# A change to a kernel

A Trainium2 kernel in Tile. Each change is traced through the code before it is run; then its result is given, and at the end why.

## The inputs

From the reference program:

~~~python
D_MODEL = 1024
BATCH = 1
SEQ = 1024
DEPTH = 2
GRID_W = 64
CTX_LEN = 256
HD = 64
D_A = D_MODEL // 2
D_B = D_MODEL - D_A
H_A = D_A // (2 * HD)
H_B = D_B // HD
QBLK = 128
WIN_R = 8
WIN_C = 16
ROPE_THETA = 10000.0
D_RNN = D_MODEL
N_RG_BLOCKS = 8
RG_BW = D_RNN // N_RG_BLOCKS
RG_C = 8.0
CONV_RNN = 4
D_FF = ((8 * D_MODEL // 3 + 127) // 128) * 128
CONV_FFN = 3
N_EVEN = (DEPTH + 1) // 2
N_ODD = DEPTH // 2
DEEPNORM_ALPHA = (2 * DEPTH) ** 0.25
DEEPNORM_BETA = (8 * DEPTH) ** -0.25
NORM_EPS = 1e-5
kernel_name = 'hybrid_diffattn_natten_rglru_dit'
_drawn_inputs = setup_inputs
def setup_inputs(seed: int = 0) -> dict:
    key = jax.random.key(seed)
    keys = list(jax.random.split(key, 40))
    f32 = jnp.float32
    def nrm(shape, scale):
        return jax.random.normal(keys.pop(), shape, f32) * scale
    u = jax.random.uniform(keys.pop(), (N_ODD, 2, D_RNN), f32, 0.81, 0.998)
    s = u ** (1.0 / RG_C)
    beta = DEEPNORM_BETA
    return {
        'x': nrm((BATCH, SEQ, D_MODEL), 1.0),
        'c': nrm((BATCH, D_MODEL), 1.0),
        'ctx': nrm((BATCH, CTX_LEN, D_MODEL), 1.0),
        'c_ctx': nrm((D_MODEL,), 1.0),
        'ada_w': nrm((DEPTH, D_MODEL, 6 * D_MODEL), 0.5 * D_MODEL ** -0.5),
        'ada_b': nrm((DEPTH, 6 * D_MODEL), 0.01),
        'ln1_g': 1.0 + nrm((DEPTH, D_MODEL), 0.02),
        'ln1_b': nrm((DEPTH, D_MODEL), 0.02),
        'ln2_g': 1.0 + nrm((DEPTH, D_MODEL), 0.02),
        'ln2_b': nrm((DEPTH, D_MODEL), 0.02),
        'ffn_w_up': nrm((DEPTH, D_MODEL, 2 * D_FF), D_MODEL ** -0.5),
        'ffn_conv_w': nrm((DEPTH, CONV_FFN, 2 * D_FF), CONV_FFN ** -0.5),
        'ffn_conv_b': nrm((DEPTH, 2 * D_FF), 0.01),
        'ffn_w_down': nrm((DEPTH, D_FF, D_MODEL), beta * D_FF ** -0.5),
        'att_w_in': nrm((N_EVEN, D_MODEL, 3 * (D_A + D_B)), D_MODEL ** -0.5),
        'att_w_out': nrm((N_EVEN, D_A + D_B, D_MODEL), beta * (D_A + D_B) ** -0.5),
        'diff_lq1': nrm((N_EVEN, HD), 0.1),
        'diff_lk1': nrm((N_EVEN, HD), 0.1),
        'diff_lq2': nrm((N_EVEN, HD), 0.1),
        'diff_lk2': nrm((N_EVEN, HD), 0.1),
        'diff_subln_g': 1.0 + nrm((N_EVEN, 2 * HD), 0.02),
        'na_rpb': nrm((N_EVEN, H_B, 2 * WIN_R - 1, 2 * WIN_C - 1), 0.02),
        'rnn_w_in': nrm((N_ODD, D_MODEL, 2 * D_RNN), D_MODEL ** -0.5),
        'rnn_conv_w': nrm((N_ODD, CONV_RNN, D_RNN), CONV_RNN ** -0.5),
        'rnn_conv_b': nrm((N_ODD, D_RNN), 0.01),
        'rg_a_param': jnp.log(s) - jnp.log1p(-s),
        'rg_wa': nrm((N_ODD, 2, N_RG_BLOCKS, RG_BW, RG_BW), RG_BW ** -0.5),
        'rg_ba': nrm((N_ODD, 2, N_RG_BLOCKS, RG_BW), 0.01),
        'rg_wx': nrm((N_ODD, 2, N_RG_BLOCKS, RG_BW, RG_BW), RG_BW ** -0.5),
        'rg_bx': nrm((N_ODD, 2, N_RG_BLOCKS, RG_BW), 0.01),
        'rnn_w_out': nrm((N_ODD, D_RNN, D_MODEL), beta * D_RNN ** -0.5),
    }
def setup_inputs(seed=0):
    import zlib
    import numpy as np
    out = dict(_drawn_inputs(seed))
    spreads = {}
    factors = {'ctx': 3.754,
     'ada_b': 5.01,
     'ffn_conv_b': 34.593,
     'diff_lq1': 8.0,
     'diff_lk1': 8.0,
     'diff_lq2': 8.0,
     'diff_lk2': 8.0,
     'diff_subln_g': 52.436,
     'na_rpb': 64.0,
     'rnn_conv_b': 8.0,
     'rg_ba': 64.0,
     'rg_bx': 64.0}
    for name, (base, spread) in spreads.items():
        noise = np.random.default_rng([zlib.crc32(name.encode()), seed]).standard_normal(out[name].shape)
        drawn = base * np.exp(spread * noise) if base else spread * noise
        out[name] = jnp.asarray(drawn.astype(out[name].dtype))
    for name, factor in factors.items():
        out[name] = (out[name] * factor).astype(out[name].dtype)
    return out
~~~

## The kernel

This version passes the check below. Parts that the changes do not touch are left out, as marked.

~~~python
import itertools
from contextlib import ExitStack
import numpy as np
import concourse.bass as bass
import concourse.tile as tile
from concourse import mybir
F32 = mybir.dt.float32
F32R = mybir.dt.float32r
AF = mybir.ActivationFunctionType
ALU = mybir.AluOpType
AX = mybir.AxisListType
PSUM = bass.MemoryType.PSUM
DRAM = bass.MemoryType.DRAM
P = 128
D = 1024
KD = D // P
TL = 1024
TC = 256
T = TL + TC
NT = T // P
NTL = TL // P
GW = 64
DFF = 2816
KF = DFF // P
HF = KF // 2
ALPHA = float(np.float32((2 * 2) ** 0.25))
EPS = 1e-5
LAM0 = 0.8 - 0.6
NEG = -1e30
CHUNKS = ((0, 512), (512, 512), (1024, 256))
LCHUNKS = CHUNKS[:2]
KEEP = 2
KEEP_LAST = 3
FINISH = "VVVVMMDD"
C_LN = 0
C_FC = C_LN + 64
C_RC = C_FC + 352
C_RG = C_RC + 40
C_END = C_RG + 48
class Kernel:
    def __init__(self, nc, tc, es, a):
        self.nc, self.tc, self.a, self.es = nc, tc, a, es
        self.turns = {}
        self.pe_key = self.ld_key = None
        self.rooms = 0
        self.cast = None
        self.ahead = {}
# ... lines 48 to 50 left out
        d = es.enter_context(tc.tile_pool(name="dram", bufs=1, space=DRAM))
        self.qk_s = [d.tile([2, P, T], F32, name=f"qk_s{i}", tag=f"qk_s{i}") for i in range(16)]
        self.v_s = d.tile([NT, P, D], F32, name="v_s", tag="v_s")
        self.att_s = d.tile([KD, P, T], F32, name="att_s", tag="att_s")
        self.g_s = d.tile([KF, P, T], F32, name="g_s", tag="g_s")
        self.tw_s = d.tile([2, HF, 2, P, D], F32, name="tw_s", tag="tw_s")
        self.sa_s = d.tile([2, HF, 2, P, TL], F32, name="sa_s", tag="sa_s")
        self.x_s = [d.tile([NT, P, D], F32, name=f"x_s{i}", tag=f"x_s{i}") for i in range(3)]
        self.gate_s = d.tile([2, 2, KD, 2, P], F32, name="gate_s", tag="gate_s")
        self.r_s = d.tile([KD, P, TL], F32, name="r_s", tag="r_s")
    def pool(self, es, name, bufs, space=bass.MemoryType.SB, **kw):
        return es.enter_context(self.tc.tile_pool(name=name, bufs=bufs, space=space,
                                                  reuse_waits="tile", **kw))
    def ld(self, out, in_):
        i = self.nc.sync.dma_start(out=out, in_=in_)
        if self.ld_key:
            self.in_turn(self.ld_key, i)
        return i
    def st(self, out, in_):
        return self.nc.sync.dma_start(out=out, in_=in_)
    def in_turn(self, key, first, last=None):
        if key in self.turns:
            self.after(first, self.turns[key])
        self.turns[key] = last or first
    def after(self, ins, prev):
        self.tc.add_manual_dep(ins.ins, prev.ins.name, mybir.DependencyInfo(
            mybir.DependencyClass.NoSync, mybir.DependencyReason.DATA), reason="order")
    def split(self, raw, h, l, sub=None):
        self.cast = self.nc.scalar.copy(h, raw)
        return (sub or self.nc.vector).tensor_sub(l, raw, h.bitcast(F32))
    def load_split(self, pool, src, shape, tag, rbufs, bufs, sub=None, cast=None):
        raw = pool.tile(shape, F32, name=tag + "r", tag=tag + "r", bufs=rbufs)
        h = pool.tile(shape, F32R, name=tag + "h", tag=tag + "q", bufs=bufs)
        l = pool.tile(shape, F32R, name=tag + "l", tag=tag + "q", bufs=bufs)
        self.ld(raw, src)
        if cast is None:
            self.split(raw, h, l, sub)
        else:
            cast.tensor_copy(h, raw)
            sub.tensor_sub(l, raw, h.bitcast(F32))
        return h, l
    def weight(self, src, shape=(P, KD, P), sub=None, cast=None):
        return self.load_split(self.ring, src, list(shape), "w", 3, 6, sub or self.nc.gpsimd, cast)
    def mm3(self, out, a, b, first=True, last=True, **kw):
        mm = self.nc.tensor.matmul
        i = mm(out, a[0], b[0], start=first, stop=False, **kw)
        mm(out, a[0], b[1], start=False, stop=False, **kw)
        j = mm(out, a[1], b[0], start=False, stop=last, **kw)
        if self.pe_key:
            self.in_turn(self.pe_key, i, j)
    def bcast_row(self, tile_, row):
        self.ld(tile_, row.to_broadcast([P, row.shape[-1]]))
    def setup(self):
        nc, c, a = self.nc, self.const, self.a
        craw = c.tile([P, KD, 2], F32, name="craw")
        self.ld(craw, a["cc"])
        cs = c.tile([P, KD, 2], F32, name="cs")
        nc.scalar.activation(cs, craw, AF.Silu)
        self.s4 = c.tile([P, KD, 4], F32R, name="s4")
        nc.scalar.copy(self.s4[:, :, 0:2], cs)
        nc.vector.tensor_sub(self.s4[:, :, 2:4], cs, self.s4[:, :, 0:2].bitcast(F32))
        self.sel = c.tile([5, 2], F32, name="sel")
        self.ld(self.sel, a["sel"])
        self.ident = c.tile([P, P], F32, name="ident")
        self.cv = c.tile([P, C_END], F32, name="cv")
        self.mhalf = c.tile([P, 1], F32, name="mhalf")
        nc.gpsimd.memset(self.mhalf, -0.5)
        self.modc = [c.tile([P, 6, KD, 2], F32, name=f"modc{l}") for l in range(2)]
        self.modA = [c.tile([P, KD, 2], F32, name=f"modA{i}") for i in range(3)]
        self.modB = [c.tile([P, KD, 2], F32, name=f"modB{i}") for i in range(3)]
    def setup2(self, tmp):
# ... lines 122 to 124 left out
        lq = tmp.tile([P, 4, 64], F32, name="lq")
        self.ld(lq, a["lqk"].unsqueeze(0).to_broadcast([P, 4, 64]))
        self.gv = c.tile([P, 1], F32, name="gv")
        self.ld(self.gv, a["subln"])
        nc.vector.tensor_scalar_mul(self.gv, self.gv, 1.0 - LAM0)
        lp = tmp.tile([P, 2, 64], F32, name="lp")
        ls = c.tile([P, 2], F32, name="ls")
        self.nlam = c.tile([P, 1], F32, name="nlam")
# ... lines 133 to 137 left out
    def lnv(self, l, which):
        return self.cv[:, C_LN + (l * 4 + which) * 8:C_LN + (l * 4 + which) * 8 + 8]
    def fold(self, i, l_ln, ln, l_mod, sh, sc, n=2):
        nc = self.nc
        g = self.lnv(l_ln, ln).unsqueeze(2).to_broadcast([P, KD, n])
        b = self.lnv(l_ln, ln + 1).unsqueeze(2).to_broadcast([P, KD, n])
        m = self.modc[l_mod]
        A, B = self.modA[i][:, :, :n], self.modB[i][:, :, :n]
        nc.vector.tensor_mul(A, m[:, sc, :, :n], g)
        nc.vector.tensor_mul(B, m[:, sc, :, :n], b)
        nc.vector.tensor_add(B, B, m[:, sh, :, :n])
    def ada(self, pool, jobs, b, apart=False):
        nc = self.nc
        nr = max(2 if l == 0 or part < 2 else 1 for l, part in jobs)
        rows = pool.tile([P, nr, D], F32, name="c_rows")
        self.ld(rows, self.a["c_rows"][:nr].unsqueeze(0).to_broadcast([P, nr, D]))
        nc.scalar.activation(rows, rows, AF.Silu)
        bias = pool.tile([P, 2, 6, KD], F32, name="ada_b")
        self.ld(bias, self.a["ada_b"])
        have = []
        def turned(l, part, k):
            w = self.ring.tile([P, D], F32, name="wr", tag="wr")
            self.ld(w, self.a["ada_w"][l, part, k])
            return w
        for l, part in jobs:
            n = 2 if l == 0 or part < 2 else 1
            assert n <= nr
            sums = pool.tile([P, KD, 2], F32, name="sums", tag="sums", bufs=2)
            for k in range(KD):
                w = have.pop(0) if have else turned(l, part, k)
                if apart:
                    at = jobs.index((l, part)) * KD + k + 1
                    if at < len(jobs) * KD:
                        have.append(turned(*jobs[at // KD], at % KD))
                    if k % 2:
                        yield
                for s in range(n):
                    out = w if s == n - 1 else self.banks(b, w=D)
                    nc.vector.scalar_tensor_tensor(out, w, 1.0, rows[:, s], op0=ALU.mult, op1=ALU.mult,
                                                   accum_out=sums[:, k, s:s + 1])
                if k < KD - 1:
                    yield
            nc.vector.scalar_tensor_tensor(
                self.modc[l][:, part, :, :n], sums[:, :, :n], 1.0 if part in (1, 4) else 0.0,
                bias[:, l, part].unsqueeze(2).to_broadcast([P, KD, n]), op0=ALU.add, op1=ALU.add)
            if part in (2, 5):
                row = (pool.tile([KD, 2, P], F32, name="row", tag="row") if n == 2 else
                       self.ln.tile([P, 512], F32, name="m", tag="m", bufs=2)[:KD, :2 * P].rearrange(
                           "k (s c) -> k s c", s=2))
                ps = self.bank()[:KD, :n * P]
                for s in range(n):
                    nc.tensor.transpose(ps[:, s * P:(s + 1) * P], self.modc[l][:, part, :, s], self.ident)
                nc.scalar.copy(row[:, :n], ps.rearrange("k (s c) -> k s c", s=n))
                self.st(self.gate_s[l, part // 3, :, :n], row[:, :n])
            yield
    def rows_to_channels(self, pool, ps, bias, dsts):
        nc = self.nc
        rows = pool.tile([5, 512], F32, name="ada_rows", tag="ada_rows", bufs=2)
# ... lines 196 to 204 left out
        for i, (dst, part) in enumerate(dsts):
# ... lines 206 to 210 left out
    def alloc_h(self, es, **kw):
        pool = self.pool(es, "h", 1, **kw)
        self.hh = pool.tile([P, KD, T], F32R, name="hh")
        self.hl = pool.tile([P, KD, T], F32R, name="hl")
    def alloc_q(self, es, ctx):
        pool = self.pool(es, "hq", 1, side="right")
        two = lambda name, w=(KD // 2, 512): tuple(pool.tile([P, *w], F32R, name=name + i) for i in "hl")
        self.q = {n: two(n) for n in ("b11", "b21", "b22")}
        self.hc = two("hc", (KD, TC)) if ctx else None
        self.room4 = self.pool(es, "b12", 1, side="right")
        tiles = [self.room4.tile([P, 2, 512], F32R, name="b12", tag=f"b12{k}") for k in range(KD // 2)]
        self.q["b12"] = tuple([t[:, i] for t in tiles] for i in range(2))
        raw = None if ctx else self.pool(es, "raw", 1, side="right")
        self.raw = None if ctx else [raw.tile([P, 2, 512], F32, name="raw", tag=f"raw{k}")
                                     for k in range(KD // 2)]
    def modulate_q(self, ys, t0, fold):
# ... lines 227 to 229 left out
        A, B = self.modA[fold], self.modB[fold]
        for k in range(KD):
# ... lines 232 to 234 left out
            m = (self.raw[k][:, half, c0:c0 + n] if self.raw and k < KD // 2 else
                 self.ln.tile([P, 512], F32, name="m", tag="m", bufs=2)[:, :n])
# ... lines 237 to 243 left out
    def part(self, n, k):
        return tuple(x[k] if isinstance(x, list) else x[:, k] for x in self.q[n])
    def sums(self, es):
        K = range(KD // 2)
        add, sub = self.nc.vector.tensor_add, self.nc.vector.tensor_sub
        pool = self.pool(es, "hq1", 1)
        tiles = {(n, k): pool.tile([P, 2, 512], F32R, name=n, tag=f"{n}{k}")
# ... lines 251 to 255 left out
        tmp = lambda: pool.tile([P, 512], F32, name="tq", tag="tq", bufs=2)
        def plus(t, x, n, k, first, second):
            h, l = (i.bitcast(F32) for i in self.part(n, k))
            first(t, x, h)
            second(t, t, l)
        def minus(n1, n2, k):
            t = tmp()
            if self.raw and n1 == "b12":
                sub(t, self.raw[k][:, 1], self.raw[k][:, 0])
                return t
            h, l = (i.bitcast(F32) for i in self.part(n1, k))
            if self.raw and n2 == "b12":
                sub(t, h, self.raw[k][:, 1])
            else:
                plus(t, h, n2, k, sub, sub)
            add(t, t, l)
            return t
# ... lines 273 to 284 left out
        for k in K:
            t = minus("b21", "t2", k)
            tiles["t4", k] = self.room4.tile([P, 2, 512], F32R, name="t4", tag=f"b12{k}")
# ... lines 288 to 292 left out
    def down_sums(self, pool, l, n, part=slice(None), gap=0):
        sub = self.nc.vector.tensor_sub
        todo = [(k, c) for k in range(HF) for c in range(0, 512, n)][part]
        have = []
        def fetch():
            k, c = todo.pop(0)
            view = lambda ap: ap.rearrange("p (h c) -> p h c", h=2)[:, :, c:c + n]
            if gap:
                xy = (pool or self.ring).tile([P, 2, 2, n], F32, name="tw", tag="room" if pool else "wr")
                x, y = xy[:, 0], xy[:, 1]
            else:
                x, y = (pool.tile([P, 2, n], F32, name="tw", tag=f"tw{i}", bufs=2) for i in range(2))
            self.ld(x, view(self.a["w_dn"][l, k]))
            self.ld(y, view(self.a["w_dn"][l, HF + k]))
            have.append((k, view, x, y))
        fetch()
        yield
        while have:
            for _ in range(gap - 1):
                yield
            k, view, x, y = have.pop(0)
            if not gap and todo:
                fetch()
                yield
            w11, w12, w21, w22 = x[:, 0], x[:, 1], y[:, 0], y[:, 1]
            sub(w11, w12, w11)
            sub(w12, w22, w12)
            self.st(view(self.tw_s[l, k, 0]), x)
            yield
            sub(w22, w22, w11)
            sub(w21, w21, w22)
            self.st(view(self.tw_s[l, k, 1]), y)
            yield
            if gap and todo:
                fetch()
                yield
    def block(self, out, w, c0, cn, more=()):
        more = iter(more)
        for k in range(KD):
            self.mm3(out, (w[0][:, k], w[1][:, k]),
                     (self.hh[:, k, c0:c0 + cn], self.hl[:, k, c0:c0 + cn]), k == 0, k == KD - 1)
            next(more, None)
    def qkv(self, esa):
        nc, a = self.nc, self.a
        with ExitStack() as es:
# ... lines 338 to 341 left out
            with ExitStack() as es1:
                vp = self.pool(es1, "vproj", 1)
                wv = []
                def w_v(half, k):
                    raw = self.ring.tile([P, 512], F32, name="wvr", tag="wr")
                    h = vp.tile([P, 512], F32R, name="wvh", tag=f"wvh{k}")
                    lo = vp.tile([P, 512], F32R, name="wvl", tag=f"wvl{k}")
                    self.ld(raw, a["w_v"][half, k])
                    self.split(raw, h, lo, nc.vector if half else nc.gpsimd)
                    wv.append((h, lo))
                def v_part(half, t, ps, ks):
                    sl = slice(t * P, (t + 1) * P)
                    for k in ks:
                        self.mm3(ps, (hh[:, k, sl], hl[:, k, sl]), wv[8 * half + k], k == 0,
                                 k == KD - 1)
                    if k == KD - 1:
                        v = vp.tile([P, 512], F32, name="v", tag="v", bufs=2)
                        nc.scalar.copy(v, ps)
                        self.st(self.v_s[t, :, half * 512:half * 512 + 512], v)
                self.ld_key, self.pe_key = "start", "start_pe"
                for q in range(4):
                    rows = self.banks(7)
                    for c in range(4):
                        raw = self.sets[0].tile([P, 2, 512], F32, name="ada_raw",
                                                tag=("kh0", "kh1", "kl0", "kl1", "v")[(4 * q + c) % 5])
                        w = [self.ring.tile([P, 2, 512], F32R, name="w" + i, tag="wq", bufs=6)
# ... lines 368 to 386 left out
                    for k in (2 * q, 2 * q + 1):
                        xr = self.sets[0].tile([P, T], F32, name="x_raw",
# ... lines 389 to 418 left out
            with ExitStack() as es1:
                qp = self.pool(es1, "qkproj", 1)
                more = self.ada(qp, [(0, p) for p in (2, 3, 4, 5)] + [(1, 0), (1, 1)], 0)
                cos = qp.tile([P, TL], F32, name="cos")
                sin = qp.tile([P, TL], F32, name="sin")
# ... lines 424 to 428 left out
                for n, i in enumerate((0, 4, 1, 5, 2, 6, 3, 7, 8, 12, 9, 13, 10, 14, 11, 15)):
# ... lines 430 to 440 left out
                    q = qp.tile([P, T], F32, name="q", tag="q", bufs=2)
                    h = qp.tile([P, T], F32R, name="qh", tag="qh")
# ... lines 443 to 449 left out
                    if i < 8:
                        rot = qp.tile([P, TL], F32, name="rot", tag="rot")
# ... lines 452 to 462 left out
    def heads(self, n, out):
# ... lines 464 to 466 left out
        v = pool.tile([P, NT, P], F32, name="v", tag="v")
        out.append((parts, v))
        for m in range(2):
            rows = slice(m * 64, m * 64 + 64)
            qs = pool.tile([P, T], F32R, name="qs", tag=f"qs{m}")
            kh = pool.tile([P, T], F32R, name="kh", tag=f"kh{m}")
            kl = pool.tile([P, T], F32R, name="kl", tag=f"kl{m}")
# ... lines 474 to 480 left out
        self.ld(v, self.v_s[:, :, n * P:(n + 1) * P].rearrange("t p e -> p t e"))
    def dve(self, ins):
        self.in_turn("att_dve", ins)
    def pl(self, ins):
        self.in_turn("att_pool", ins)
    def act(self, *args, **kw):
        self.in_turn("att_act", self.nc.scalar.activation(*args, **kw))
    def mm(self, *args, **kw):
        self.in_turn("att_pe", self.nc.tensor.matmul(*args, **kw))
    def turn(self, out, in_):
        self.in_turn("att_pe", self.nc.tensor.transpose(out, in_, self.ident))
    def room(self):
        self.rooms = self.rooms % 4 + 1
        i = self.rooms - 1
        return (self.pool_p if i < 2 else self.pool_a).tile([P, T], F32, name="p", tag=f"p{i % 2}")
    def scores(self, out, parts, tq, k0, n):
        qs, kh, kl = parts
        q = qs[:, tq:tq + P]
        self.mm(out, q, kh[:, k0:k0 + n], start=True, stop=False)
        self.mm(out, q, kl[:, k0:k0 + n], start=False, stop=True)
    def attention(self):
        with ExitStack() as es:
# ... lines 503 to 505 left out
            units = [(d, h, b) for h in range(4) for b in range(NTL + 1)]
            nd = len(units)
            units += [(n, h, j, m) for h in range(4) for j in range(NTL + 1) for m in range(2)
                      if j < NTL or m == 0]
            steps = [self.first] + [o.unit(*u) for o, *u in units[1:]]
            due = []
            def s(i, n=1):
                if 0 <= i < len(units):
                    for _ in range(n):
                        next(steps[i], None)
            def done(i):
                if 0 <= i < nd and units[i][2] == NTL:
                    due.append((i + (3 if i < nd - 1 else 6), units[i][0].finish(units[i][1])))
            def f(i, n=1):
                if due and due[0][0] <= i:
                    for _ in range(n):
                        if next(due[0][1], 0) == 0:
                            due.pop(0)
                            break
            for i in range(nd):
                last = i == nd - 1
                o, h, b = units[i]
                s(i + 1)
# ... lines 529 to 543 left out
            for i in range(nd, len(units) + 2):
                s(i + 2)
                if i == nd:
                    s(i - 1)
                s(i + 1)
                t = i - 1
                if t >= nd:
                    s(t, 2)
                    f(i, 2)
                if i < len(units):
                    n.ahead(*units[i][1:])
                if 0 <= i - len(units) + 5 < 3:
                    self.weight_ahead(i - len(units) + 5)
                if i == nd:
                    s(nd - 1, 2)
                    done(nd - 1)
                elif t > nd:
                    s(t - 1, 2)
    def weight_ahead(self, k):
        raw = self.ring.tile([P, D], F32, name="wr", tag="wr", bufs=3)
        h, l = (self.ring.tile([P, D], F32R, name="w" + i, tag="wq", bufs=6) for i in "hl")
        self.ld(raw, self.a["w_ao"][k])
        self.act(h, raw, AF.Copy)
        self.dve(self.nc.vector.tensor_sub(l, raw, h.bitcast(F32)))
        self.ahead[k] = h, l
    def turn_out(self, o, blk, scale, bank):
        st = self.pool_a.tile([P, T], F32, name="st", tag="st", bufs=1)
        for g0 in range(0, NT, 4):
            gn = min(4, NT - g0)
            ot = self.banks(next(bank), w=gn * P)
            for i in range(gn):
                self.turn(ot[:, i * P:(i + 1) * P], o[:, g0 + i])
            yield
            self.act(st[:, g0 * P:(g0 + gn) * P], ot, AF.Copy, scale=scale)
            if g0 + 4 >= NT:
                self.st(self.att_s[blk], st)
            yield
    def gates(self, pool, l, which, n):
        out = []
        for s in range(n):
            g = pool.tile([P, D], F32, name=f"g{s}")
            src = self.gate_s[l, which, :, s].unsqueeze(0)
            self.ld(g.rearrange("p (k c) -> p k c", k=KD), src.to_broadcast([P, KD, P]))
            out.append(g)
        return out
    def ln_vecs(self, pool, l, which, name="lnv"):
        out = []
        for i in range(2):
            t_ = pool.tile([P, D], F32, name=f"{name}{i}")
            self.bcast_row(t_, self.a["lnv"][l * 4 + which * 2 + i:l * 4 + which * 2 + i + 1])
            out.append(t_)
        return out
    def ln_tile(self, pool, y, x, last):
        nc = self.nc
        s4 = pool.tile([P, 4], F32, name="s4", tag="s4", bufs=4)
# ... lines 599 to 608 left out
    def modulate(self, ys, t0, fold):
# ... lines 610 to 612 left out
        A, B = self.modA[fold], self.modB[fold]
        sl = slice(t0 * P, t0 * P + n)
        for k in range(KD):
# ... lines 616 to 618 left out
            m = self.ln.tile([P, 512], F32, name="m", tag="m", bufs=2)
# ... lines 620 to 624 left out
    def spare(self, which):
        which = itertools.cycle(which)
        self.bank = lambda: self.banks(next(which))
    def banks(self, i, n=1, w=None):
        return self.pb[:, i * 512:i * 512 + (w or n * 512)]
    def proj_ln(self, src, w, nk, l, which, nt, x_in, x_out, nx, fold, sizes, more=(), held={},
# ... lines 631 to 633 left out
        with ExitStack() as es:
# ... lines 635 to 639 left out
            def fetch(t):
                x = xs[t] = pool.tile([P, D], F32, name="x", tag="x", bufs=4)
                self.ld(x, x_in[t])
                if norm_in is not None:
                    nc.vector.tensor_mul(x, x, gi[0])
                    nc.vector.tensor_add(x, x, gi[1])
            for size in sizes:
# ... lines 647 to 657 left out
                for k in range(nk):
# ... lines 659 to 670 left out
                    else:
                        hl = (self.sets[0].tile([P, T], F32R, name="a", tag=("qs0", "kh0", "kl0")[k % 3])
                              if first else
                              self.aring.tile([P, T], F32R, name="a", tag=f"a{next(self.aslot)}"))
# ... lines 675 to 677 left out
                    else:
                        ar = (self.sets[0].tile([P, 512], F32, name="ar", tag=("qr", "kr", "v")[k % 3])
                              if first else
                              self.aring.tile([P, 512], F32, name="ar", tag="ar", bufs=3))
# ... lines 682 to 712 left out
                def norm(t):
                    self.ln_tile(pool, ys[t], xs.pop(t), False)
                for (t, half), o in zip(group, acc):
                    hs = slice(half * 512, half * 512 + 512)
                    if half == 0:
                        ys[t] = self.ln.tile([P, T], F32, name="y", tag=f"y{t % 5}")[:, :D]
# ... lines 719 to 737 left out
        return left
    def finish_rows(self, x_out, t, y, sums, gb):
        nc = self.nc
        halves = [slice(i * 512, i * 512 + 512) for i in range(2)]
# ... lines 742 to 755 left out
    def chain(self, left):
        while left:
            for _ in left[0]:
                yield
            left.pop(0)
    def conv(self, c, u, cvw):
        nc, n = self.nc, u.shape[-1]
        nc.scalar.activation(c, u, AF.Identity, scale=cvw[:, 1:2], bias=cvw[:, 3:4])
        nc.vector.scalar_tensor_tensor(c[:, 1:], u[:, :n - 1], cvw[:, 0:1], c[:, 1:],
                                       op0=ALU.mult, op1=ALU.add)
        nc.vector.scalar_tensor_tensor(c[:, :n - 1], u[:, 1:], cvw[:, 2:3], c[:, :n - 1],
                                       op0=ALU.mult, op1=ALU.add)
    def quarters(self, j, l, order):
        nc, half = self.nc, KD // 2
        have = {}
        def load(part):
            r = self.ring.tile([P, KD, P], F32, name="wr", tag="wr")
            self.ld(r, self.a["w_up"][l, part * KF + j])
            have[f"a{part + 1}1"], have[f"a{part + 1}2"] = r[:, :half], r[:, half:]
# ... lines 775 to 778 left out
        def parts(x, sub):
            i = next(self.wslot)
            w = (self.ring.tile([P, 2, half, P], F32R, name="wq", tag="wq", bufs=6) if i < 6 else
                 self.aring.tile([P, T], F32R, name="aq", tag=f"a{i - 6}")[:, :D].rearrange(
                     "p (i k c) -> p i k c", i=2, k=half))
            self.split(x, w[:, 0], w[:, 1], sub)
            return w
        def tmp():
            return self.aring.tile([P, 512], F32, name="sq", tag="ar", bufs=3).rearrange(
                "p (k c) -> p k c", k=half)
# ... lines 789 to 792 left out
        def get(n):
            if n not in have and n[0] == "a":
                load(1)
            if n not in have:
                x, y, op = made[n]
                x, y = get(x), get(y)
                have[n] = tmp()
                op(have[n], x, y)
            return have[n]
        for n in order:
            yield n, parts(get(n), dve if n[0] == "a" else pl)
    SEVEN = {"p1": ("a11", "b11"), "p2": ("a12", "b21"), "p6": ("s2", "t2"), "p5": ("s1", "t1"),
             "p7": ("s3", "t3"), "p3": ("s4", "b22"), "p4": ("a22", "t4")}
    AHEAD = 4
    def ffn_up(self, l, nt, left, plain, lanes, jobs=()):
        nc, a = self.nc, self.a
        ctx, n = nt > NTL, nt * P
        left = self.chain(left)
        half = KD // 2
        self.plain = plain
        cg, cv = (["cg"], ["cv"]) if ctx else ([], [])
        seq = [(j, i) for j in range(2) for i in ("g0", "v0")]
        seq += [(j, i) for j in range(2) for i in cg + cv + ["g1", "v1"]]
        seq += [(j, i) for j in range(2, plain) for i in ["g0", "v0"] + cg + cv + ["g1", "v1"]]
        begin = len(seq)
        seq += [(plain, i) for i in ["p1", "p2", "p3"] + cg + ["p5", "p6", "p7"]]
        seq += [(plain + 1, "p1")] + [(plain, i) for i in ["p4"] + cv]
        seq += [(j, i) for j in range(plain + 1, KF)
                for i in ["p1", "p2"] + cg + ["p6", "p5", "p7", "p3", "p4"] + cv][1:]
        ends = lambda j: "v1" if j < plain else "cv" if ctx else "p4"
        wants = lambda i: (("a11", "a12") if i in ("cg", "g0", "g1") else ("a21", "a22")
                           if i in ("cv", "v0", "v1") else self.SEVEN[i][:1])
        with ExitStack() as es:
            self.spare((6, 7))
            more, rooms = self.beside(l, jobs, lambda: room()), []
            def room():
                if not rooms:
                    rooms.append(self.pool(es, "room", 1))
                return rooms[0]
            making, made = {}, {}
            u, c, small, held = {}, {}, {}, {}
            def make(j, names):
                if j == plain + 1 and plain in making:
                    made[plain].update(making[plain])
                if j not in making:
                    order = [w for jj, i in seq if jj == j for w in wants(i)]
                    if j == plain:
                        order[order.index("s4"):order.index("s4")] = ["s1", "s2"]
                    making[j], made[j] = self.quarters(j, l, list(dict.fromkeys(order))), {}
                    next(making[j])
                while not all(i in made[j] for i in names):
                    k, w = next(making[j])
                    made[j][k] = w
            def lane(i):
                return self.ln.tile([P, T], F32, name="lane", tag=f"y{lanes[i]}")
            def copy(ps):
                t_ = self.ln.tile([P, 512], F32, name="m", tag="m", bufs=2)
                nc.scalar.copy(t_, ps)
                return t_
            def chan(j, part):
                at = C_FC + (l * 44 + part * KF + j) * 4
                return self.cv[:, at:at + 4]
            def gate(j):
                if (j, 0) not in c:
                    c[j, 0] = lane(3)
                if ctx and j < plain:
                    self.conv(c[j, 0][:, TL:], self.banks(6 + j % 2)[:, :TC], chan(j, 0))
                self.conv(c[j, 0][:, :TL], u[j, 0][:, :TL], chan(j, 0))
                nc.scalar.activation(c[j, 0][:, :n], c[j, 0][:, :n], AF.Gelu_apprx_tanh)
            def value(j):
                c[j, 1] = lane(4)
                self.conv(c[j, 1][:, :TL], u[j, 1][:, :TL], chan(j, 1))
            def bank(j, i):
                A, B, C = (3 * (j % 2) + b for b in range(3))
                if i in ("cg", "cv"):
                    return self.banks(6 + j % 2)[:, TC * (i == "cv"):][:, :TC]
                if j < plain:
                    at = {"g0": A, "v0": B, "g1": (2, 0, 2)[j], "v1": (5, 1, 5)[j]}[i]
                    return self.banks(3 + at if j == 2 and i[1] == "0" else at)
                if j == plain and i == "p5":
                    return self.banks(B)
                return self.banks({"p1": A, "p6": A, "p7": A, "p4": A, "p2": B, "p5": C, "p3": C}[i])
            def value0(j):
                u[j, 1] = lane(2)
                nc.scalar.copy(u[j, 1][:, :512], held.pop(j))
            def finish(at, j, i):
                A, B, C = (self.banks(3 * (j % 2) + b) for b in range(3))
                X = self.banks(6 + j % 2)
# ... lines 881 to 907 left out
                elif i == "p6":
                    small[j, 2] = copy(A)
                    if j == plain:
# ... lines 911 to 913 left out
                        gate(j)
                elif i == "p5":
                    small[j, 5] = copy(B if j == plain else C)
                elif i == "p7":
                    u[j, 1] = lane(2)
                    nc.vector.tensor_add(u[j, 1][:, 512:TL], A, small.pop((j, 5)))
                elif i == "p3":
                    if j > plain:
                        nc.vector.tensor_add(u[j, 0][:, 512:TL], C, small.pop((j, 2)))
                        gate(j)
                elif i == "p4":
                    nc.scalar.copy(u[j, 1][:, :512], A)
                    value(j)
                elif i == "cv" and j >= plain:
                    self.conv(c[j, 1][:, TL:], X[:, TC:], chan(j, 1))
                if i == ends(j):
                    g = u.pop((j, 0))
                    nc.vector.tensor_mul(g[:, :n], c.pop((j, 0))[:, :n], c.pop((j, 1))[:, :n])
                    u.pop((j, 1))
                    self.st(self.g_s[j, :, :n], g[:, :n])
                    del made[j], making[j]
                    if j >= HF:
                        both.append(g)
                if j >= HF and i == ("p3" if j < KF - 1 else ends(j)):
                    f = room().tile([P, TL], F32, name="f", tag="room") if i == "p3" else lane(4)[:, :TL]
                    self.ld(f, self.g_s[j - HF, :, :TL])
                    other.append(f)
                if j > HF:
                    more_sums(j - HF - 1, i)
            def more_sums(k, i):
                if i not in ("p2", "p6", "p5"):
                    return
                g, f = both[0], other[0]
                a11, a21, a12, a22 = f[:, :512], f[:, 512:TL], g[:, :512], g[:, 512:TL]
                if i == "p2":
                    nc.vector.tensor_add(a22, a21, a22)
                elif i == "p6":
                    nc.vector.tensor_sub(a21, a11, a21)
                    nc.vector.tensor_sub(a11, a22, a11)
                    self.st(self.sa_s[l, k, 1], f)
                else:
                    nc.vector.tensor_sub(a12, a12, a11)
                    self.st(self.sa_s[l, k, 0], g[:, :TL])
                    both.pop(0)
                    other.pop(0)
            sums, made_sums = iter(()), 0
            both, other = [], []
            for at, (j, i) in enumerate(seq):
# ... lines 962 to 965 left out
                if at == 4:
                    for _ in left:
                        pass
                    sums = self.sums(es)
                if i in ("g0", "v0", "g1", "v1"):
                    work = [(w[wn], self.part("b" + bn, k), k) for wn, bn in zip(
                        wants(i), ("11", "21") if i[1] == "0" else ("12", "22")) for k in range(half)]
                elif i in ("cg", "cv"):
                    work = [(w[wants(i)[k // half]], [x[:, k] for x in self.hc], k % half)
                            for k in range(KD)]
                else:
                    wn, hn = self.SEVEN[i]
                    if hn == "t4":
                        for _ in sums:
                            pass
                    work = [(w[wn], self.part(hn, k), k) for k in range(half)]
                begins = i[0] != "p" or i in ("p1", "p2", "p5") or j == plain and i == "p3"
                for at_k, (p, h, k) in enumerate(work):
                    self.mm3(bank(j, i), (p[:, 0, k], p[:, 1, k]), h, at_k == 0 and begins,
# ... lines 985 to 987 left out
                finish(at, j, i)
                if at >= 4 and i not in ("cg", "cv") and (at >= begin or made_sums < 2 * half):
                    next(sums, None)
                    made_sums += 1
                if at >= begin + 9 and i not in ("cg", "cv"):
                    next(more, None)
            for _ in more:
                pass
            def rest():
                for i in ("p2", "p6", "p5"):
                    yield
                    more_sums(KF - 1 - HF, i)
            return rest()
    def beside(self, l, jobs, room):
        if l == 0:
            with ExitStack() as es:
                yield from self.ada(self.pool(es, "up", 1), jobs, 6, True)
            yield from self.down_sums(None, 1, 256, slice(0, 13), 3)
        else:
            yield from self.down_sums(room(), 1, 256, slice(13, None), 4)
    def down(self, l, nt, x_in, x_out, nx, fold, norm_in, rest):
        nc, w = self.nc, self.a["w_dn"][l]
        es = ExitStack()
        pool = self.pool(es, "pj", 1)
        gt = self.gates(pool, l, 1, 1 + (nt > NTL))
        gi = self.ln_vecs(pool, *norm_in, "in")
        gb = None if fold is not None else self.ln_vecs(pool, l, 1)
        ys, xs, sums, left = {}, {}, {}, [rest]
        last = lambda t: fold is None and FINISH[t] in "DM"
        half = lambda i: slice(i * 512, i * 512 + 512)
        H = NTL // 2
        def fetch(t):
            x = xs[t] = pool.tile([P, D], F32, name="x", tag="x", bufs=4 if fold is not None else NTL)
            i = self.ld(x, x_in[t])
            m = nc.vector.tensor_mul(x, x, gi[0])
            if fold is None:
                self.after(i, self.loading)
                self.after(m, self.splitting)
            nc.vector.tensor_add(x, x, gi[1])
        def put(t, i, sums_):
            if t not in ys:
                ys[t] = self.ln.tile([P, T], F32, name="y", tag=f"y{t % 5}")[:, :D]
            nc.vector.tensor_mul(ys[t][:, half(i)], sums_, gt[t >= NTL][:, half(i)])
        def norm(t):
            sums[t] = self.ln_tile(pool, ys[t], xs.pop(t), last(t))
            if t >= nx:
                return
            if fold is not None:
                self.st(x_out[t], ys[t])
            elif last(t):
                self.finish_rows(x_out, t, ys[t], sums[t], gb)
            else:
                left.append(scaled(t))
        def scaled(t):
            y = ys[t]
            nc.vector.tensor_mul(y, y, gb[0])
            yield
            nc.vector.tensor_add(y, y, gb[1])
            self.st(x_out[t], y)
            yield
        def kept(name, u):
            return pool.tile([P, 512], F32, name=name, tag=f"{name}{u}")
        def run(acc, n, a, b, fresh, stop, want=(), keep=0):
            want, before, ready, steps = iter(want), self.chain(left), [], 0
            wide = acc[0][1] is not None
            for k in range(n):
                ar = self.aring.tile([P, 512], F32, name="ar", tag="ar", bufs=3)
                hl = self.aring.tile([P, T], F32R, name="a", tag=f"a{next(self.aslot)}")
# ... lines 1056 to 1061 left out
                else:
                    raw = self.ring.tile([P, 512], F32, name="wr", tag="wr")
                    wq = self.ring.tile([P, 2, 512], F32R, name="wq", tag="wq", bufs=6)
# ... lines 1065 to 1090 left out
        A, B = ([(self.banks(i + s), None, i) for i in range(H)] for s in (0, 4))
# ... lines 1092 to 1104 left out
        p1, p5 = ([kept(n, u) for u in range(H)] for n in ("p1", "p5"))
        for o, _, u in A:
            nc.scalar.copy(p1[u], o)
        run(B, HF, lambda k: g[HF + k, :, r1], lambda k: w[HF + k][:, r1], True, True)
        for o, _, u in B:
# ... lines 1110 to 1113 left out
        for o, _, u in A:
# ... lines 1115 to 1117 left out
        for o, _, u in B:
# ... lines 1119 to 1121 left out
        for o, _, u in B:
# ... lines 1123 to 1128 left out
        for o, _, u in A:
# ... lines 1130 to 1132 left out
        for o, _, u in A:
# ... lines 1134 to 1140 left out
    def rnn(self, left):
        nc, a = self.nc, self.a
        left = self.chain(left)
        es = ExitStack()
        pool = self.pool(es, "rnn", 1)
        ap = self.cv[:, C_RG:C_RG + 16]
        t16 = lambda n: pool.tile([P, 16], F32, name=n)
# ... lines 1148 to 1164 left out
        big = lambda tag, bufs=1, w=T, dt=F32: pool.tile([P, w], dt, name=tag, tag=tag, bufs=bufs)
        px, py, pg = self.banks(0, w=T), self.banks(3, w=TL), self.banks(5, w=T)
        act = nc.scalar.activation
        def turn(*args, **kw):
            self.in_turn("rnn", act(*args, **kw))
        def lane(i, n):
            j = {0: 0, 1: 1, 4: 2}.get(i)
            if j is None and n % 2:
                return big(f"lane{i}")
            if n % 2:
                return self.aring.tile([P, T], F32, name="lane", tag=f"a{j}")
            return self.ln.tile([P, T], F32, name="lane", tag=f"y{i}")
        def dve(ins):
            self.in_turn("rnn_dve", ins)
        def gelu(n):
            yg = lane(4, n)[:, :TL]
            turn(yg, py, AF.Gelu_apprx_tanh)
            return yg
        def gates(n, g, xs, x, yg):
# ... lines 1184 to 1229 left out
            self.st(self.r_s[n], yg)
        def between(more, half, end):
            for k in range(KD):
                if k == KD // 2 - 1 and half or k == KD - 1 and end:
                    next(more)
                yield
        more = iter(())
        held = {}
        self.pe_key = "rnn_pe"
        for n in range(KD):
# ... lines 1240 to 1272 left out
            raw = self.aring.tile([P, 512], F32, name="ar", tag="ar", bufs=3)
            g = [pool.tile([P, 4, P], F32R, name=f"wg{i}", tag=f"wg{i}") for i in range(2)]
# ... lines 1275 to 1278 left out
        def rest():
            with es:
                yield from more
        return rest(), held
    def run(self):
# ... lines 1284 to 1286 left out
        self.pb = self.pool(esa, "banks", 1, PSUM).tile([P, 8 * 512], F32, name="pb")
# ... lines 1288 to 1300 left out
        def begun():
            es0.close()
            self.alloc_q(esh, True)
# ... lines 1304 to 1312 left out
        more, held = self.rnn(left)
        def begun():
            es1.close()
            self.alloc_q(esh, False)
# ... lines 1317 to 1322 left out
class DiffAttention:
    def __init__(self, kn):
        self.kn = kn
        self.heads, self.outs = [], {}
        for _ in kn.heads(0, self.heads):
            pass
        self.next = iter(())
    def ahead(self, h, b):
        kn = self.kn
        if b == 1:
            self.next = kn.heads(h + 1, self.heads)
            next(self.next)
        elif 1 < b < NTL:
            next(self.next, None)
    def unit(self, h, b):
# ... lines 1338 to 1340 left out
        small = lambda name, w: kn.pool_p.tile([P, w], F32, name=name, tag=name, bufs=4)
# ... lines 1342 to 1372 left out
        wT = pool.tile([P, T], F32, name="wT", tag="wT", bufs=4)
        def turn(g):
            pt = kn.banks((6, 7, 6)[g])
            w = min(4, nt * nk - 4 * g)
            for j in range(w):
                kn.turn(pt[:, j * P:(j + 1) * P], p[0][:, (4 * g + j) * P:(4 * g + j + 1) * P])
            return wT[:, 4 * g * P:(4 * g + w) * P], pt[:, :w * P]
# ... lines 1380 to 1385 left out
        if b == 0:
            self.outs[h] = pool.tile([P, NT, P], F32, name="o", tag="o", bufs=2)
        o = self.outs[h]
        rs = pool.tile([P, 2], F32, name="rs", tag="rs", bufs=2)
# ... lines 1390 to 1397 left out
        for t in range(nt):
            sq = pool.tile([P, P], F32, name="sq", tag="sq", bufs=2)
# ... lines 1400 to 1405 left out
    def finish(self, h):
        return self.kn.turn_out(self.outs[h], h, self.kn.gv, itertools.repeat(6))
class NatAttention:
    plan = "hthhtttthht"
    def __init__(self, kn, heads):
        self.kn, self.pool = kn, kn.pool_a
        self.cm = self.pool.tile([P, GW], F32, name="cm")
        kn.ld(self.cm, kn.a["colmask"])
        self.heads, self.bias, self.outs = heads, {}, {}
        self.slot, self.pair = 0, 4
        self.first = self.tables(0)
    def tables(self, pr):
        nc = self.kn.nc
        bt, bi = self.bias[pr] = [], []
        for m in range(2):
            b_ = self.pool.tile([P, 15, GW], F32, name="bt", tag=f"bt{m}", bufs=2)
# ... lines 1422 to 1427 left out
            i_ = self.pool.tile([P, 9, GW], F32, name="bi", tag=f"bi{m}", bufs=2)
# ... lines 1429 to 1433 left out
    def ahead(self, pr, j, m):
        if pr < 3 and (j, m) == (1, 0):
            self.next = {"h": self.kn.heads(5 + pr, self.heads), "t": self.tables(pr + 1)}
        i = 2 * j + m - 2
        if pr < 3 and 0 <= i < len(self.plan):
            next(self.next[self.plan[i]], None)
    @staticmethod
    def window(j):
        return (2 * j - 4, 9, 192) if 2 <= j <= 5 else (0 if j < 2 else 8, 8, 0)
    def unit(self, pr, j, m):
# ... lines 1444 to 1449 left out
        nm, ss, rr = (kn.pool_p.tile([P, 4], F32, name=s, tag=s, bufs=4)[:, :nu] for s in ("nm", "ss", "rr"))
        r0, nr, c0 = self.window(j)
        if j < NTL:
# ... lines 1453 to 1459 left out
            mx = kn.pool_p.tile([P, 2], F32, name="mx", tag="mx", bufs=4)
# ... lines 1461 to 1478 left out
        if m == 0:
            self.rb = pool.tile([P, 4, GW], F32, name="rb", tag="rb", bufs=3)
# ... lines 1481 to 1483 left out
        pT = pool.tile([P, T], F32, name="wT", tag="wT", bufs=4)
# ... lines 1485 to 1498 left out
        if pr not in self.outs:
            self.outs[pr] = pool.tile([P, T], F32, name="o", tag="o", bufs=2)
# ... lines 1501 to 1532 left out
def _blocks(w, n):
    k, c = w.shape
    return np.ascontiguousarray(w.reshape(k // P, P, c // n, n).transpose(2, 1, 0, 3))
def _chan(v):
    v = v.reshape(-1, v.shape[-1] // P, P)
    return v.reshape(-1, P).T
def _layout(inp):
    f = {k: np.asarray(v) for k, v in inp.items()}
    o = {}
    lat, ctx = f["x"][0], f["ctx"][0]
# ... lines 1543 to 1599 left out
    o["cos"] = np.ascontiguousarray(np.tile(np.cos(ang), (2, 1)))
    o["sin"] = np.ascontiguousarray(np.tile(np.sin(ang) * sign, (2, 1)))
    return o
def kernel(**inputs):
# ... lines 1604 to 1608 left out
    a = {n: nc.dram_tensor(n, v.shape, mybir.dt.from_np(v.dtype), kind="ExternalInput").ap()
         for n, v in arrays.items()}
    out = nc.dram_tensor("out", (NTL, P, D), F32, kind="ExternalOutput").ap()
# ... lines 1612 to 1618 left out
~~~

## The check

Each version is built for the chip and then run in the instruction-level simulator with its race detector on. The run must end, and the outputs must be finite and agree with the reference within bounds. A version can fail by a data race, a semaphore race, a deadlock, NaN or inf, wrong values, a read of memory that it has not written, or a refusal by the build. The simulator fills memory that was never written with NaN and refuses most reads of bytes that still belong to an earlier tile. Tile gives a tile its slot at its first write; tiles of one tag take their slots in the order in which the code first writes them, while other ready work may be reordered; a deadlock over slots is found when the kernel is built. The race detector takes semaphore waits and drains, with what follows from them, as order. Queue order serves between TensorE's matmuls and transposes, except in the row-tile case below; on another engine it does not order a compute instruction's write after an earlier compute instruction's read, whatever the distance. It also counts as data races, when nothing orders them, two engines on one PSUM bank and 32-partition quadrant, reads included; two matmuls from different row tiles of one tiling mode into one bank and quadrant; and two Pool instructions in which different Q7 cores both read or both write the same 16 partitions, the cores being counted from each operand's start partition. A wait on an engine's compute instruction covers its earlier compute instructions. Most reads of SBUF or PSUM bytes last written under another tensor's name are refused, padding included.

## Change 1, to the kernel above

~~~diff
--- before.py
+++ after.py
@@ -31,6 +31,7 @@
 LCHUNKS = CHUNKS[:2]
 KEEP = 2
 KEEP_LAST = 3
+EARLY = 5
 FINISH = "VVVVMMDD"
 C_LN = 0
 C_FC = C_LN + 64
@@ -290,8 +291,11 @@
                 es_t.close()
                 self.q["t4"] = tuple([tiles["t4", k][:, i] for k in K] for i in range(2))
             yield
-    def down_sums(self, pool, l, n, part=slice(None), gap=0):
-        sub = self.nc.vector.tensor_sub
+    def down_sums(self, pool, l, n, part=slice(None), gap=0, turn=None):
+        def sub(*args):
+            ins = self.nc.vector.tensor_sub(*args)
+            if turn:
+                turn(ins)
         todo = [(k, c) for k in range(HF) for c in range(0, 512, n)][part]
         have = []
         def fetch():
@@ -509,6 +513,7 @@
                       if j < NTL or m == 0]
             steps = [self.first] + [o.unit(*u) for o, *u in units[1:]]
             due = []
+            sums = self.down_sums(self.pool(es, "tw1", 1), 1, 512, slice(EARLY, None), 0, self.dve)
             def s(i, n=1):
                 if 0 <= i < len(units):
                     for _ in range(n):
@@ -550,8 +555,12 @@
                 if t >= nd:
                     s(t, 2)
                     f(i, 2)
+                if i > nd + 3 and i % 3 == 0:
+                    next(sums, None)
                 if i < len(units):
                     n.ahead(*units[i][1:])
+            for _ in sums:
+                pass
                 if 0 <= i - len(units) + 5 < 3:
                     self.weight_ahead(i - len(units) + 5)
                 if i == nd:
@@ -824,7 +833,7 @@
                            if i in ("cv", "v0", "v1") else self.SEVEN[i][:1])
         with ExitStack() as es:
             self.spare((6, 7))
-            more, rooms = self.beside(l, jobs, lambda: room()), []
+            more, rooms = self.beside(l, jobs), []
             def room():
                 if not rooms:
                     rooms.append(self.pool(es, "room", 1))
@@ -934,20 +943,20 @@
                     del made[j], making[j]
                     if j >= HF:
                         both.append(g)
-                if j >= HF and i == ("p3" if j < KF - 1 else ends(j)):
-                    f = room().tile([P, TL], F32, name="f", tag="room") if i == "p3" else lane(4)[:, :TL]
+                if j >= HF and i == (("p3" if ctx else "p4") if j < KF - 1 else ends(j)):
+                    f = room().tile([P, TL], F32, name="f", tag="room") if j < KF - 1 else lane(4)[:, :TL]
                     self.ld(f, self.g_s[j - HF, :, :TL])
                     other.append(f)
                 if j > HF:
                     more_sums(j - HF - 1, i)
             def more_sums(k, i):
-                if i not in ("p2", "p6", "p5"):
+                if i not in when:
                     return
                 g, f = both[0], other[0]
                 a11, a21, a12, a22 = f[:, :512], f[:, 512:TL], g[:, :512], g[:, 512:TL]
-                if i == "p2":
+                if i == when[0]:
                     nc.vector.tensor_add(a22, a21, a22)
-                elif i == "p6":
+                elif i == when[1]:
                     nc.vector.tensor_sub(a21, a11, a21)
                     nc.vector.tensor_sub(a11, a22, a11)
                     self.st(self.sa_s[l, k, 1], f)
@@ -958,6 +967,7 @@
                     other.pop(0)
             sums, made_sums = iter(()), 0
             both, other = [], []
+            when = ("p2", "p6", "p5") if ctx else ("p6", "p5", "p7")
             for at, (j, i) in enumerate(seq):
                 for jj, ii in seq[at:at + self.AHEAD]:
                     make(jj, wants(ii))
@@ -994,17 +1004,15 @@
             for _ in more:
                 pass
             def rest():
-                for i in ("p2", "p6", "p5"):
+                for i in when:
                     yield
                     more_sums(KF - 1 - HF, i)
             return rest()
-    def beside(self, l, jobs, room):
+    def beside(self, l, jobs):
         if l == 0:
             with ExitStack() as es:
                 yield from self.ada(self.pool(es, "up", 1), jobs, 6, True)
-            yield from self.down_sums(None, 1, 256, slice(0, 13), 3)
-        else:
-            yield from self.down_sums(room(), 1, 256, slice(13, None), 4)
+            yield from self.down_sums(None, 1, 256, slice(0, 2 * EARLY), 3)
     def down(self, l, nt, x_in, x_out, nx, fold, norm_in, rest):
         nc, w = self.nc, self.a["w_dn"][l]
         es = ExitStack()
~~~

### Trace

1. The diff, hunk by hunk.
   - `EARLY = 5` is added.
   - `down_sums` gains `turn`; `sub` now wraps `tensor_sub` and calls `turn(ins)` when given.
   - `attention` creates `sums` over a new SBUF pool `tw1` (tags `tw0`, `tw1`, 2 bufs each, shape `[P, 2, 512]`), layer 1, `n=512`, slice 5 onward, turn `self.dve`.
   - In the second attention loop, `next(sums, None)` is added under `i > nd + 3 and i % 3 == 0`. After `n.ahead(...)` comes `for _ in sums:` with `pass`, and the old statements follow it.
   - `ffn_up`: `beside` loses its room argument; the load of `f` moves to `p4` when `ctx` is false; `more_sums` follows `when`.
   - `beside`: layer 0 makes pieces 0 to 9 at `n=256`; layer 1 makes none.

2. Coverage of `tw_s[1]`. With `n=256`, `todo` has 11 × 2 = 22 entries, and `slice(0, 10)` covers k = 0 to 4, both column offsets. With `n=512`, `range(0, 512, 512)` gives one entry per k, so 11 entries, and `slice(5, None)` covers k = 5 to 10. Every k is written once; `slice(0, 2 * EARLY)` matches `slice(EARLY, None)`.

3. `sub` in `down_sums`. Without `turn` it issues the same `tensor_sub`. With `self.dve` it adds a NoSync edge in the chain `att_dve`, in code order on the Vector engine. Can that chain cycle? Each call points only to an earlier traced instruction. Data waits are still Tile's, from the accesses to `x` and `y`. The operands are F32 SBUF views of 128 partitions, legal for VectorE.

4. Slots of `tw1`: with `gap` 0, `fetch` takes `tw0` and `tw1`, two buffers each. The generator pops piece 5, fetches piece 6, then subtracts and stores piece 5. Piece 7 is fetched only after the stores of piece 5 have been traced, so its slot can be released. The pool adds 4 × 4 KiB = 16 KiB per partition. The attention pools are partly left out, so no total can be formed.

5. The indentation of the middle hunk. `for _ in sums:` stands at 12 spaces, the level of `for i in range(nd, len(units) + 2):`; it therefore ends that loop. `pass` stands at 16, and so do the kept lines `if 0 <= i - len(units) + 5 < 3:`, `if i == nd:` and `elif t > nd:`. Python accepts this: they become the body of `for _ in sums:`. The `i` loop now ends at `n.ahead(*units[i][1:])`.

6. How often does the new body run? Units: `nd` = 4 × 9 = 36, and the second kind adds 4 × (8 × 2 + 1) = 68, so `len(units)` = 104 and `i` runs 36 to 105. The added `next(sums, None)` fires for i = 42, 45, …, 105, which is 22 calls. The generator has 6 pieces: one yield after the first fetch, three for each of five pieces and two for the last, 18 in all. It is exhausted at the 19th call, i = 96. Hence `for _ in sums:` makes zero trips and its whole body is dead code.

7. What is lost, first trip, i = 36. Before, `i == nd` ran `s(35, 2)` and `done(35)`. Unit 35 is `(d, 3, 8)`, with `units[35][2] == NTL`, and `done` is what appends `finish(3)` to `due`. Lines 529 to 543 of the first loop are left out, but the printed `last = i == nd - 1` and the call `done(nd - 1)` in the second loop place this last head's finish here. It is now never called.

8. A middle trip, i = 60. `s(62)`, `s(61)` and `s(59, 2)` still run, but `s(58, 2)` does not. A neighbourhood unit j receives one step at i = j − 2, one at j − 1, two at j + 1, and its last two, formerly at j + 2, never. The same holds to the last trip, i = 105. The generator bodies are partly left out, so which statements lie in those two steps is not printed.

9. What does the missing `finish(3)` write? It returns `self.kn.turn_out(self.outs[h], h, ...)`, which ends in `self.st(self.att_s[blk], st)` with `blk` = 3. No other printed line stores that block of `att_s`. `att_s` is one DRAM tile `[KD, P, T]`; earlier heads write blocks 0 to 2, so the tile exists and block 3 stays unwritten. Blocks 4 to 7 belong to the neighbourhood heads, whose tails are cut too.

10. Is block 3 read? `weight_ahead` reads `w_ao` for the attention output projection, whose contraction covers D = 8 × 128 channels, the eight blocks of `att_s`. The calling line in `run` is left out, but the output projection has no other printed stored source. Its loads would fetch DRAM bytes nobody wrote, which the simulator holds as NaN.

11. `weight_ahead` is also never called, so `self.ahead` stays empty. Does a consumer index it unconditionally? The lines in `proj_ln` and `run` are left out, so a build failure there is only possible.

12. `ffn_up` with `ctx` false: the order is p1, p2, p6, p5, p7, p3, p4. At j's `p4`, `both.append(g)` precedes the load of `f`; at j + 1, `p6` adds, `p5` stores `f` and `p7` stores `g` and pops. The next `f` is taken at `p4`, after the last read of the old one at `p7`, so the single `room` buffer can be released. `rest` walks the same `when` for the last pair. With `ctx` true the condition reduces to the former `p3` and `p2, p6, p5`.

13. `beside` for l = 1 yields nothing and is still a generator because of its `yield from`, so `next(more, None)` is harmless.

14. Ranking. The dead loop body is certain on every schedule: the last differential head's finish and the last two steps of every neighbourhood unit disappear. The first consequence expected is the output projection reading `att_s` regions never written. A NaN report is the same fault seen later; a missing entry in `self.ahead` or too little space for `tw1` is only possible. The forecast is a read of unwritten memory.

Verdict before the run: it reads memory that it has not written, or goes out of bounds (chance of passing: 2 in 100).

### Result

The version produced NaN or inf.

~~~text
NonfiniteError: att_s_80 has 49152 nan elements, 100%
~~~

## Trying a fix

Steps 5 to 10 found this: the misplaced `for _ in sums:` swallowed the loop's tail. `att_s_80` is `att_s`; its 49152 NaN, 100%, are 128 × 384, likely one projection load over three token tiles. The drain must follow the complete loop body.

~~~diff
--- before.py
+++ after.py
@@ -560,6 +560,4 @@
                 if i < len(units):
                     n.ahead(*units[i][1:])
-            for _ in sums:
-                pass
                 if 0 <= i - len(units) + 5 < 3:
                     self.weight_ahead(i - len(units) + 5)
@@ -569,4 +567,6 @@
                 elif t > nd:
                     s(t - 1, 2)
+            for _ in sums:
+                pass
     def weight_ahead(self, k):
         raw = self.ring.tile([P, D], F32, name="wr", tag="wr", bufs=3)
~~~

Every trip again takes the last two steps of its unit, calls `done(nd - 1)` at i = 36 and calls `weight_ahead` three times, so all blocks of `att_s` are written. The drain stays as a guard after the loop. The build already accepted `tw1` with 16 KiB, but the restored tail and the tiles of the three weights now join the schedule, where a slot deadlock could show. The moved loads of `f` are a smaller risk. Passing is likely. Chance of passing: 86 in 100.

The patched version passed the check.

The run confirms that the loop tail's place was the fault: the patch cures it, adds no order and gives up nothing of the change; it was not run on a chip. "Every trip again takes the last two steps of its unit" is false: at i = 37, `t > nd` does not hold, so no such call is made. The 128 × 384 load shape was a guess at left-out lines.

## Why change 1 failed

Two rules decide: Python ends a block at the first line of smaller indentation and gives the deeper lines to the new header, and the check fills unwritten memory with NaN. Before the change the tail, with `done(nd - 1)`, `s(t - 1, 2)` and the call of `weight_ahead`, belonged to the `i` loop. A run on a chip would go wrong too: work is missing from the program, so the projection would consume whatever bytes DRAM held.

The trace in hindsight. The cause was right, but the reported outcome was not the one forecast: the run gave NaN, where step 14 said "The forecast is a read of unwritten memory". Its "A NaN report is the same fault seen later" is right about the fault but not borne out in its "later": the message names `att_s` itself. Steps 5 and 6 decided the case; recounted, 36 + 68 = 104 units, 18 yields, 22 calls and exhaustion at i = 96 all hold. Steps 7, 9 and 10 rest partly on left-out lines of `attention`, `proj_ln` and `run`. The result settles step 11: the empty `self.ahead` did not stop the build. It settles step 4 as well: the `tw1` pool found space, and the patched version keeps it.

To carry over. When a statement is inserted into the middle of a Python loop body, check its indentation against the kept lines below it, and count how many trips, if any, the loop that now owns them makes.
